# A change to a kernel

A Trainium2 kernel in Tile. Each change is traced through the code before it is run; then its result is given, and at the end why.

## The inputs

From the reference program:

~~~python
D_MODEL = 1024
BATCH = 1
SEQ = 1024
DEPTH = 2
HEAD_DIM = 64
N_HEADS_A = 8
N_HEADS_B = 8
N_KV_HEADS_B = 2
DILATED_BRANCHES = ((128, 1), (512, 4), (2048, 16))
WINDOW_B = 128
REL_BUCKETS = 32
REL_MAX_DIST = 1024
N_REL_HEADS = N_HEADS_A + N_HEADS_B
D_ATTN_IN = (3 * N_HEADS_A + N_HEADS_B + 2 * N_KV_HEADS_B) * HEAD_DIM
D_ATTN_OUT = (N_HEADS_A + N_HEADS_B) * HEAD_DIM
RWKV_HEAD = 64
RWKV_HEADS = D_MODEL // RWKV_HEAD
DECAY_LORA = 64
AAA_LORA = 64
GATE_LORA = 128
D_FF = 4 * D_MODEL
N_ATTN_LAYERS = (DEPTH + 1) // 2
N_RWKV_LAYERS = DEPTH // 2
NORM_EPS = 1e-6
GN_EPS = 64e-5
NEG_INF = -1e30
kernel_name = 'hybrid_dilated_swa_rwkv7_encoder'
F32 = jnp.float32
_drawn_inputs = setup_inputs
def setup_inputs(seed: int = 0) -> dict:
    key = jax.random.key(seed)
    ks = iter(jax.random.split(key, 40))
    def nrm(shape, scale):
        return scale * jax.random.normal(next(ks), shape, F32)
    NA, NR, D = N_ATTN_LAYERS, N_RWKV_LAYERS, D_MODEL
    return {
        'x': nrm((BATCH, SEQ, D), 1.0),
        'rel_table': nrm((REL_BUCKETS, N_REL_HEADS), 0.5),
        'norm_g': 1.0 + nrm((DEPTH, 4, D), 0.05),
        'attn_w_in': nrm((NA, D, D_ATTN_IN), D ** -0.5),
        'attn_sink': nrm((NA, N_HEADS_B), 0.5),
        'attn_w_out': nrm((NA, D_ATTN_OUT, D), D_ATTN_OUT ** -0.5),
        'rk_mu_prev': jax.random.uniform(next(ks), (NR, 6, D), F32, 0.0, 0.5),
        'rk_mu_next': jax.random.uniform(next(ks), (NR, 6, D), F32, 0.0, 0.5),
        'rk_w_r': nrm((NR, D, D), D ** -0.5),
        'rk_w_k': nrm((NR, D, D), D ** -0.5),
        'rk_w_v': nrm((NR, D, D), D ** -0.5),
        'rk_w_o': nrm((NR, D, D), D ** -0.5),
        'rk_k_k': 0.85 + nrm((NR, D), 0.05),
        'rk_k_a': 1.0 + nrm((NR, D), 0.05),
        'rk_r_k': nrm((NR, RWKV_HEADS, RWKV_HEAD), 0.1),
        'rk_gn_w': 1.0 + nrm((NR, D), 0.05),
        'rk_gn_b': nrm((NR, D), 0.02),
        'rk_w0': -2.0 + nrm((NR, 2, D), 1.0),
        'rk_w1': nrm((NR, 2, D, DECAY_LORA), D ** -0.5),
        'rk_w2': nrm((NR, 2, DECAY_LORA, D), 0.1 * DECAY_LORA ** -0.5),
        'rk_a0': nrm((NR, 2, D), 0.5),
        'rk_a1': nrm((NR, 2, D, AAA_LORA), D ** -0.5),
        'rk_a2': nrm((NR, 2, AAA_LORA, D), 0.5 * AAA_LORA ** -0.5),
        'rk_g1': nrm((NR, 2, D, GATE_LORA), D ** -0.5),
        'rk_g2': nrm((NR, 2, GATE_LORA, D), GATE_LORA ** -0.5),
        'mlp_w1': nrm((DEPTH, D, D_FF), D ** -0.5),
        'mlp_w2': nrm((DEPTH, D_FF, D), D_FF ** -0.5),
    }
def setup_inputs(seed=0):
    import zlib
    import numpy as np
    out = dict(_drawn_inputs(seed))
    spreads = {}
    factors = {'attn_sink': 8.0, 'rk_gn_b': 5.948, 'rk_w1': 5.927, 'rk_w2': 6.125}
    for name, (base, spread) in spreads.items():
        noise = np.random.default_rng([zlib.crc32(name.encode()), seed]).standard_normal(out[name].shape)
        drawn = base * np.exp(spread * noise) if base else spread * noise
        out[name] = __import__('jax').numpy.asarray(drawn.astype(out[name].dtype))
    for name, factor in factors.items():
        out[name] = (out[name] * factor).astype(out[name].dtype)
    return out
~~~

## The kernel

This version passes the check below. Parts that the changes do not touch are left out, as marked.

~~~python
import numpy as np
from contextlib import ExitStack
import concourse.bass as bass
import concourse.tile as tile
from concourse import mybir
F32 = mybir.dt.float32
F32R = mybir.dt.float32r
AF = mybir.ActivationFunctionType
ALU = mybir.AluOpType
AX = mybir.AxisListType
PSUM = bass.MemoryType.PSUM
DRAM = bass.MemoryType.DRAM
P = 128
T = 1024
D = 1024
FF = 4096
KT = D // P
# ... lines 18 to 20 left out
def fsl(i, n):
    return slice(i * n, (i + 1) * n)
class Ctx:
    pass
def setup_consts(tc, ctx, ap):
    nc = tc.nc
    g = Ctx()
    cp = ctx.enter_context(tc.tile_pool(name="consts", bufs=1))
# ... lines 29 to 42 left out
def norm_feed(tc, g, es, grow, put, bank=None):
    nc = tc.nc
    sp = es.enter_context(tc.tile_pool(name="nf", bufs=2, side="right"))
    if bank is None:
        pp = es.enter_context(tc.tile_pool(name="nfp", bufs=2, space=PSUM, side="right"))
        bank = lambda: pp.tile([P, 512], F32, tag="pt", name="pt")
    grow_t = sp.tile([P, D], F32, name="ngrow", bufs=1)
    nc.gpsimd.dma_start(out=grow_t, in_=grow.partition_broadcast(P))
    def feed(tt, h):
        un = sp.tile([P, D], F32, tag="un", name="un")
        ss = sp.tile([P, 1], F32, tag="ss", name="ss")
        nc.scalar.activation(un, h, AF.Square, scale=1.0 / 32, accum_out=ss)
        r = rstd_of(nc, g, sp, ss, "rs")
        nc.vector.scalar_tensor_tensor(out=un, in0=h, scalar=r, in1=grow_t, op0=ALU.mult, op1=ALU.mult)
# ... lines 57 to 62 left out
def split_u(tc, es, es_f, g, grow):
# ... lines 64 to 67 left out
    def put(tt, kts, ps):
        o = (slice(None), kts, fsl(tt, P))
        nc.scalar.activation(uhi[o], ps, AF.Copy)
# ... lines 71 to 76 left out
def split_w(nc, raw, hi, lo):
    nc.scalar.activation(hi, raw, AF.Copy)
# ... lines 79 to 86 left out
def factor(nc, term, blocks, x_tile, hi, lo, add, sub):
# ... lines 88 to 92 left out
    nc.scalar.activation(hi, x, AF.Copy)
    sub.tensor_tensor(out=lo, in0=x, in1=hi, op=ALU.subtract)
def mlp_u(tc, g, es_t, es_u, es_f, grow):
# ... lines 96 to 101 left out
    def put(tt, kts, ps):
        nc.scalar.activation(u[:, kts, fsl(tt, P)], ps, AF.Copy)
        if tt < 4 and kts.start == 0:
            hi, lo = (t[:, :, fsl(tt, P)] for t in r.t[2])
            nc.scalar.activation(hi, ps, AF.Copy)
# ... lines 107 to 126 left out
def mlp(tc, g, es_t, es_u, mu, mj, h_dram, w1, w2, grow, tail):
# ... lines 128 to 130 left out
    with ExitStack() as es:
        dp = es.enter_context(tc.tile_pool(name="m_hd", bufs=1, space=DRAM))
# ... lines 133 to 135 left out
        ps = [es.enter_context(tc.tile_pool(name=f"m_ps{i}", bufs=n, space=PSUM, side=s))
              for i, (n, s) in enumerate(((6, "left"), (2, "right")))]
# ... lines 138 to 167 left out
        hs, ch = {}, {}
        def run1(p, m, w):
            c = ch.setdefault(p, {})
# ... lines 171 to 175 left out
            if m in (2, 5):
                c[m] = p1.tile([P, 512], F32, tag=f"q{m}", name="q", bufs=2)
                nc.scalar.activation(c[m], bank, AF.Copy)
# ... lines 179 to 251 left out
        def take(m):
            for i, sign in Seven.TO[m]:
                for j in range(4):
                    a = acc[i][:, j]
                    if i not in begun:
                        nc.scalar.activation(a, banks[j], AF.Copy)
# ... lines 258 to 281 left out
        for s in range(cuts[-1], NP):
# ... lines 283 to 294 left out
            for h in range(2):
                for f in range(2):
                    for x, (hi, lo), e in ((w2s, t[1], pool), (hp, t[0], dve)):
                        x, hi, lo = x[s][:, f, fsl(h, 512)], hi[f][h], lo[f][h]
                        nc.scalar.activation(hi, x, AF.Copy)
# ... lines 300 to 302 left out
        rs = [p2t(n) for n in room[:2]]
        bk = {}
        def product(tt):
            bk[tt] = [pm() for _ in range(2)]
            n, o = tt // 4, fsl(tt % 4, P)
            for i, (a, b) in enumerate(fac):
                for f in range(2):
                    for h in range(2):
                        mm3(nc, bk[tt][h], a[0][f][n][:, o], a[1][f][n][:, o], b[0][f][h], b[1][f][h],
                            i + f == 0, i == len(fac) - 1 and f == 1)
        st = {}
        def sums(tt):
            if tt + 1 < TT:
                product(tt + 1)
            if tt >= 2:
                rs.append(p2t(room[tt % 4]))
            hr, sq = (rs[tt][:, i] for i in range(2))
# ... lines 320 to 322 left out
            for h in range(2):
                dve.tensor_tensor(out=y[h], in0=y[h], in1=bk[tt][h], op=ALU.add)
# ... lines 325 to 327 left out
        def residual(tt):
            hr, sq, y, r = st[tt]
            for h in range(2):
                o = fsl(h, 512)
                dve.scalar_tensor_tensor(out=sq[:, o], in0=y[h], scalar=r, in1=grow_t[:, o], op0=ALU.mult, op1=ALU.mult)
# ... lines 333 to 347 left out
def bias_tables(tc, es, ap, bd_a, bd_b):
    nc = tc.nc
    sp = es.enter_context(tc.tile_pool(name="bt", bufs=1))
    pp = es.enter_context(tc.tile_pool(name="btp", bufs=2, space=PSUM))
    dp = es.enter_context(tc.tile_pool(name="btd", bufs=1, space=DRAM))
    row = dp.tile([16, NA + WB], F32, name="bd_r")
    tab = sp.tile([33, 16], F32, name="tab")
# ... lines 355 to 357 left out
    oh = sp.tile([33, n], F32, name="oh")
    nc.sync.dma_start(out=oh, in_=ap["c_onehot"])
    st = sp.tile([16, n], F32, name="st")
    for c0 in range(0, n, 512):
        cn = min(512, n - c0)
        ps = pp.tile([P, 512], F32, tag="ps", name="ps")
# ... lines 364 to 366 left out
    for h in range(8):
        nc.sync.dma_start(out=bd_a[h], in_=row[h:h + 1, :NA].to_broadcast([P, NA]))
    for h in range(8):
        nc.sync.dma_start(out=bd_b[h], in_=row[8 + h:9 + h, NA:].to_broadcast([P, WB]))
def skew(bd, h, off, pitch, rows, cols):
    base = bd[h]
    return bass.AP(base.tensor, base.offset + off + rows - 1, [[pitch - 1, rows], [1, cols]])
def attention(tc, g, ap, ocd):
    nc = tc.nc
    with ExitStack() as es:
        dp = es.enter_context(tc.tile_pool(name="a_d", bufs=1, space=DRAM))
# ... lines 378 to 385 left out
        with ExitStack() as e2:
            pv = e2.enter_context(tc.tile_pool(name="a_v", bufs=1))
            pv2 = e2.enter_context(tc.tile_pool(name="a_v2", bufs=2))
# ... lines 389 to 396 left out
            for tt in range(TT):
                xt = pv2.tile([P, D], F32, tag="xt", name="xt", bufs=3)
                nc.sync.dma_start(out=xt, in_=ap["x"][fsl(tt, P), :])
                feed(tt, xt)
                vn = pv2.tile([P, VROW], F32, tag="vn", name="vn")
                for c0, cn in ((0, 384), (384, 256)):
                    ps = pp.tile([P, 512], F32, tag="ps", name="ps")
# ... lines 404 to 410 left out
        cp = es.enter_context(tc.tile_pool(name="a_c", bufs=2))
        qp = es.enter_context(tc.tile_pool(name="a_q", bufs=2))
        vp = es.enter_context(tc.tile_pool(name="a_vt", bufs=1))
        bp = es.enter_context(tc.tile_pool(name="a_b", bufs=2))
        sp = es.enter_context(tc.tile_pool(name="a_s", bufs=5))
# ... lines 416 to 430 left out
        def make_q(widx):
            qs = [qp.tile([P, T], F32R, tag=f"q{j}", name=f"q{j}") for j in range(2)]
            for half, ps in project(widx):
                for j in range(2):
                    a, b = fsl(j, HD), fsl(1 - j, HD)
                    o = qs[j][:, fsl(half, 512)]
                    nc.scalar.activation(o[a], ps[a], AF.Copy, scale=-0.125)
                    nc.vector.scalar_tensor_tensor(out=o[b], in0=ps[a], scalar=-0.125, in1=o[a],
                                                   op0=ALU.mult, op1=ALU.subtract)
            return qs
        def make_k(widx):
            ks = [qp.tile([P, T], F32R, tag=f"k{j}", name=f"k{j}") for j in range(2)]
            kl = [qp.tile([P, T], F32R, tag=f"kl{j}", name=f"kl{j}") for j in range(2)]
            for half, ps in project(widx):
                hs = fsl(half, 512)
                for j in range(2):
                    a, b = fsl(j, HD), fsl(1 - j, HD)
                    nc.scalar.activation(ks[j][a, hs], ps[a], AF.Copy)
                    nc.vector.tensor_tensor(out=kl[j][a, hs], in0=ps[a], in1=ks[j][a, hs], op=ALU.subtract)
                    nc.scalar.activation(ks[j][b, hs], ps[a], AF.Copy)
# ... lines 451 to 454 left out
        def banded(tiles, q, k, bias, vtile, vcols, mneg, sink=None, W=256):
            po = None
            for i, (qsl, ksl, blocks, boff) in enumerate(tiles):
# ... lines 458 to 463 left out
                s = sp.tile([P, W], F32, tag="S", name="S")
                nc.vector.tensor_tensor_reduce(out=s[:, :n], in0=ps[:, :n], in1=bias[:, boff:boff + n], scale=1.0,
                                               scalar=BIGNEG, op0=ALU.add, op1=ALU.min, accum_out=mneg[:, i:i + 1])
                if sink is not None:
# ... lines 468 to 471 left out
                st = sp.tile([P, W], F32, tag="ST", name="ST")
                for b in range(nb):
                    nc.tensor.transpose(pt[:, fsl(b, P)], s[:, fsl(b, P)], g.ident)
                nc.scalar.activation(st[:, :n], pt[:, :n], AF.Copy)
# ... lines 476 to 482 left out
        def normalise(po, j, n, out, dall):
# ... lines 484 to 487 left out
            nc.vector.tensor_tensor(out=out, in0=po[:, :n, o0:o0 + HD],
                                    in1=rec[:, :n].unsqueeze(2).to_broadcast([P, n, HD]), op=ALU.mult)
# ... lines 490 to 496 left out
        for pr in range(4):
# ... lines 498 to 514 left out
            qs = make_q(pr)
            ks = make_k(4 + pr)
            o1, o2, o3 = (op.tile([P, TT, 130], F32, tag=f"o{i}", name=f"o{i}") for i in (1, 2, 3))
            for j in range(2):
                h = 2 * pr + j
                q, k = qs[j], ks[j]
# ... lines 521 to 555 left out
            for w, o in zip(ws, os_):
                nc.vector.tensor_tensor(out=w, in0=w, in1=sm, op=ALU.mult)
            for i in range(3):
                e = nc.vector if i == 0 else nc.gpsimd
                for j in range(2):
                    e.tensor_tensor(out=os_[i][:, :, j], in0=os_[i][:, :, j],
                                    in1=ws[i][:, :, j].unsqueeze(2).to_broadcast([P, TT, HD]), op=ALU.mult)
# ... lines 563 to 573 left out
        nc.vector.tensor_scalar(out=nsk, in0=sk, scalar1=-1.0, scalar2=None, op0=ALU.mult)
# ... lines 575 to 579 left out
        for pr in range(4):
            qs = make_q(8 + pr)
# ... lines 582 to 584 left out
            for j in range(2):
# ... lines 586 to 591 left out
                for i0, po in banded(tb, qs[j], kb[kv], bb, vb, vcols, mneg, nsk[:, h:h + 1], 384):
# ... lines 593 to 597 left out
                    nc.vector.tensor_tensor(out=oc[:, sl, fsl(j, HD)], in0=po[:, :, o0:o0 + HD],
                                            in1=dall[:, sl].unsqueeze(2).to_broadcast([P, 4, HD]), op=ALU.mult)
            nc.sync.dma_start(out=ocd[4 + pr], in_=oc)
def mix_out(tc, g, layer, o_tile, w_dram, h_in, natural, sink):
    nc = tc.nc
    with ExitStack() as es:
# ... lines 604 to 619 left out
        def split(tt, hf):
# ... lines 621 to 627 left out
            nc.scalar.activation(oh[:, ks], src, AF.Copy)
# ... lines 629 to 649 left out
        for tt in range(TT):
# ... lines 651 to 663 left out
            if tt < lead:
                y, junk = junk, [ins[tt][0][:, fsl(i, 4)] for i in range(2)]
                for i in range(2):
                    nc.scalar.activation(y[i], banks[tt][i], AF.Copy)
# ... lines 668 to 671 left out
            for i in range(2):
                o = fsl(i, 512)
                nc.vector.scalar_tensor_tensor(out=sq[:, o], in0=y[i], scalar=r, in1=grow_t[:, o], op0=ALU.mult,
                                               op1=ALU.mult)
                nc.vector.tensor_tensor(out=hr[:, o], in0=hr[:, o], in1=sq[:, o], op=ALU.add)
            sink(tt, hr)
RC = 64
HC = 8
HT = RC * HC
XP = 2 * (65 + 2 * RC)
# ... lines 682 to 684 left out
def rwkv_u(tc, g, es, ap):
# ... lines 686 to 695 left out
    nc.gpsimd.tensor_scalar(out=r.c0, in0=r.c0, scalar1=-1.0, scalar2=1.0, op0=ALU.mult, op1=ALU.add)
    def put(tt, kts, ps):
        nc.scalar.activation(u[:, kts, 1 + tt * P:1 + tt * P + P], ps, AF.Copy)
    r.put = put
    return r
def rwkv_proj(tc, g, ap, ru, dr):
    nc = tc.nc
    with ExitStack() as es:
        u, mu, c0 = ru.u, ru.mu, ru.c0
        def pool(name, bufs, side="right", st=es, space=None):
            kw = {"space": space} if space else {"side": side}
            return st.enter_context(tc.tile_pool(name=name, bufs=bufs, reuse_waits="tile", **kw))
# ... lines 708 to 721 left out
        nc.gpsimd.tensor_scalar(out=oka, in0=par[:, KA_], scalar1=-1.0, scalar2=1.0, op0=ALU.mult, op1=ALU.add)
# ... lines 723 to 727 left out
        def e64(x):
            return x.rearrange("p (e c t) -> p e c t", c=2, t=RC)
        def mix(c, kt, half, p, tag, bufs):
            at = lambda k: u[:, kt, half * 512 + k:half * 512 + 512 + k]
            x = psd.get("x", p0).tile([P, 512], F32, tag="x", name="x")
            nc.scalar.activation(x, at(1), AF.Copy, scale=c0[:, c, kt:kt + 1])
            for i in range(2):
                nc.vector.scalar_tensor_tensor(out=x, in0=at(2 * i), scalar=mu[:, i, c, kt:kt + 1], in1=x,
                                               op0=ALU.mult, op1=ALU.add)
            xh = p.tile([P, 512], F32R, tag=tag + "h", name=tag + "h", bufs=bufs)
            xl = p.tile([P, 512], F32R, tag=tag + "l", name=tag + "l", bufs=bufs)
            nc.scalar.activation(xh, x, AF.Copy)
            nc.vector.tensor_tensor(out=xl, in0=x, in1=xh, op=ALU.subtract)
            return xh, xl
        def stream(x_of, w, cols, tags, done):
            n = (cols.stop - cols.start) // P
            banks = [psd.get(t, pp).tile([P, 512], F32, tag=t, name="mm") for t in tags]
            for kt in range(KT):
# ... lines 746 to 750 left out
                nc.scalar.activation(whi, wr, AF.Copy)
# ... lines 752 to 759 left out
        def together(*streams):
            while next(streams[0], streams) is not streams:
# ... lines 762 to 773 left out
        def quad(x, pr, half):
            return x[pr // 2][:, pr % 2, ..., fsl(half, 512)] if len(x[0].shape) == 3 else x[pr // 2][:, pr % 2, :, fsl(half, 512)]
        def r_done(half):
            def done(pr, ps):
                o = po.tile([P, 512], F32, tag="o", name="o")
                nc.scalar.activation(o, ps, AF.Copy)
                nc.sync.dma_start(out=quad(dr.rk, pr, half)[:, 0], in_=o)
            return done
        ks, kks = {}, {}
        def k_done(half):
            def done(pr, ps):
                ks[pr, half] = pa.tile([P, 512], F32, tag="k", name="k", bufs=8)
                nc.scalar.activation(ks[pr, half], ps, AF.Copy)
            return done
        def v_done(half):
            def done(pr, ps):
                y = po.tile([P, 512], F32, tag="y", name="y")
                nc.sync.dma_start(out=y, in_=quad(yb, pr, half))
                o = po.tile([P, 512], F32, tag="o", name="o")
                nc.scalar.activation(o, ps, AF.Copy)
                nc.sync.dma_start(out=quad(dr.v, pr, half), in_=o)
                nc.gpsimd.tensor_tensor(out=y, in0=y, in1=o, op=ALU.mult)
                nc.sync.dma_start(out=quad(dr.y, pr, half), in_=y)
            return done
        def hidden(c, i, half):
            tgt = (tw, ta)[i]
            hs = fsl(half, 512)
            def done(_, ps):
                th = ph.tile([P, 512], F32, tag="th", name="th")
                nc.scalar.activation(th, ps, AF.Tanh if i == 0 else AF.Copy)
# ... lines 804 to 829 left out
        class Side:
# ... lines 831 to 840 left out
            def step(self):
                self.run = [x for x in self.run if next(x, 0) is None]
                for x in (self.new.pop(0) if self.new else ()):
                    if next(x, 0) is None:
                        self.run.append(x)
                return bool(self.new or self.run)
            def norm(self, nh, pr):
# ... lines 848 to 852 left out
                rs = pa.tile([P, 4, 2], F32, tag="rs", name="rs")
                flat = rs.rearrange("p c h -> p (c h)")
                nc.vector.tensor_scalar(out=flat, in0=ps[:, 0:8], scalar1=1e-24, scalar2=None, op0=ALU.max)
                nc.gpsimd.tensor_tensor(out=flat, in0=flat, in1=g.mhalf.to_broadcast([P, 8]), op=ALU.pow)
                yield
                ps = sm()
                for c in range(4):
                    for h in range(2):
                        nc.tensor.matmul(ps[fsl(h, 64), fsl(c, P)], lhsT=rs[:, c, h:h + 1].to_broadcast([P, 64]), rhs=g.ident,
                                         start=True, stop=True)
                nc.vector.scalar_tensor_tensor(out=kk, in0=ks[pr, nh], scalar=par[:, KK_, pr:pr + 1], in1=ps,
                                               op0=ALU.mult, op1=ALU.mult)
                nc.sync.dma_start(out=quad(dr.rk, pr, nh)[:, 1], in_=kk)
            def unit(self, w, nh, pr, d):
# ... lines 867 to 871 left out
                if d == 0:
# ... lines 873 to 875 left out
                    nc.sync.dma_start(out=w.r, in_=quad(dr.rk, pr, nh)[:, 0])
                flat = pa.tile([P, HC * 65], F32, tag="cs", name="cs", bufs=2)
                cs = flat.rearrange("p (e c t) -> p e c t", e=4, c=2)
                xo = pa.tile([P, 4, 2, 2, RC], F32, tag="xo", name="xo", bufs=2)
# ... lines 880 to 887 left out
                nc.vector.tensor_tensor_scan(out=flat, data0=m65, data1=flat, initial=0.0, op0=ALU.mult, op1=ALU.add)
                nc.vector.scalar_tensor_tensor(out=an, in0=a, scalar=-1.0, in1=rev(e64(kk)), op0=ALU.mult, op1=ALU.mult)
                nc.vector.tensor_scalar(out=a, in0=a, scalar1=par[:, KA_, pr:pr + 1], scalar2=oka[:, pr:pr + 1],
                                        op0=ALU.mult, op1=ALU.add)
                nc.gpsimd.tensor_tensor(out=a, in0=a, in1=rev(e64(k)), op=ALU.mult)
# ... lines 893 to 900 left out
                nc.scalar.activation(o, ps, AF.Copy)
                nc.sync.dma_start(out=quad(dr.g[d], pr, nh), in_=o)
                yield
                kr = pa.tile([P, 512], F32, tag="kr", name="kr", bufs=2)
                nc.vector.scalar_tensor_tensor(out=e64(kr), in0=rev(a), scalar=par[:, RK_, pr:pr + 1], in1=e64(w.r),
                                               op0=ALU.mult, op1=ALU.mult)
                ps = sm("s1")
                sd.last = nc.tensor.matmul(ps, lhsT=blk, rhs=kr, start=True, stop=True).ins
                yield
                if d == 0:
                    w.y = pa.tile([P, 512], F32, tag="y", name="y")
                nc.vector.tensor_tensor(out=w.y if d == 0 else kr, in0=ps, in1=o, op=ALU.mult)
                if d == 1:
                    nc.gpsimd.tensor_tensor(out=w.y, in0=w.y, in1=kr, op=ALU.add)
                    nc.sync.dma_start(out=quad(yb, pr, nh), in_=w.y)
        yb = dr.yb
        with ExitStack() as es_h:
            ph = pool("r_h", 2, "left", es_h)
            psd.update({n: pool(f"r_p{n}", b, st=es_h, space=PSUM) for n, b in (("s0", 1), ("s1", 1), ("x", 2))})
            for half in range(2):
                together(main(0, 0, half, 0, r_done(half)), gate_hidden(5, half))
                together(main(0, 0, half, 1, r_done(half)), hidden(1, 0, half), hidden(4, 1, half))
            del psd["x"]
        with ExitStack() as es_a:
            pa = pool("r_a", 2, "left", es_a)
            psd.update({n: pool(f"r_p{n}a", c, st=es_a, space=PSUM) for n, c in (("s0", 3), ("s1", 1))})
            sd = Side()
            def beside(main, n):
                acc = 0
                while True:
                    with (tc.issue_after(sd.last) if sd.last is not None else ExitStack()):
                        if next(main, 0) is not None:
                            return
                    acc += n
                    while acc >= 1:
                        sd.step()
                        acc -= 1
            pace = (1, 1, 1, 1.5)
            for half in range(2):
                for part in range(2):
                    beside(main(2, 1, half, part, k_done(half)), pace[2 * half + part - 1])
                    sd.part(half, range(4 * part, 4 * part + 4))
            beside(main(3, 2, 0, 0, v_done(0)), pace[3])
            while sd.step():
                pass
        for half, part in ((0, 1), (1, 0), (1, 1)):
            for _ in main(3, 2, half, part, v_done(half)):
                pass
def rwkv_scan(tc, g, ap, dr, yd):
    nc = tc.nc
    NS = T // P
    NX = 4 * (65 + 2 * RC)
    with ExitStack() as es:
        def pool(name, bufs, side="right", space=None):
            kw = {"space": space} if space else {"side": side}
            return es.enter_context(tc.tile_pool(name=name, bufs=bufs, reuse_waits="tile", **kw))
        NQ = 9
        sl = {}
        def slots(side, *ns):
            for n in ns:
                sl[n] = pool(f"s_q{n}", 1, side)
        slots("right", 3, 4)
        t2 = pool("s_2", 2)
        hp = pool("s_h", 3)
        lp = pool("s_l", 1)
        slots("right", 5, 6, 7)
        cp = pool("s_c", 1, "left")
        t1 = pool("s_1", 1, "left")
        te = pool("s_e", 2, "left")
        ip = pool("s_i", 1, "left")
        slots("left", 0, 1, 2, 8)
        psC = pool("s_pc", 1, space=PSUM)
        psA = pool("s_pa", 2, space=PSUM)
        psB = pool("s_pb", 1, space=PSUM)
        consts = {}
        for n in ("ones64", "center", "amask"):
            consts[n] = cp.tile([P, P], F32, name=n)
            nc.sync.dma_start(out=consts[n], in_=ap["c_" + n])
        par = cp.tile([P, 2, KT], F32, name="par")
        nc.sync.dma_start(out=par, in_=ap["rk_par"][:, 3:5])
        GW_, GB_ = 0, 1
        gneps = cp.tile([P, 1], F32, name="gneps")
        nc.vector.memset(gneps, GN_EPS)
        dp = es.enter_context(tc.tile_pool(name="s_d", bufs=2, space=DRAM))
        hbd = [[t1.tile([P, P], F32, name=f"h{d}{i}") for i in range(2)] for d in range(4)]
# ... lines 986 to 991 stand in the diff
        bk = t1.tile([P, 4, 2, 2, RC], F32, name="bk")
        for j in range(2):
            nc.gpsimd.memset(bk[fsl(1 - j, 64), :, j], 0.0)
        def psa():
            return psA.tile([P, 512], F32, tag="A", name="A")
        def psb():
            return psB.tile([P, 512], F32, tag="B", name="B", bufs=1)
        def psl():
            return psB.tile([P, 512], F32, tag="L", name="L", bufs=1)
        def c64(x):
            return x.rearrange("p (c t) -> p c t", t=RC)
        def tokens(d, e, n):
            return slice(e * P, (e + n) * P) if d == 0 else slice((NS - e - n) * P, (NS - e) * P)
        def ordered(x, d):
            return (x if d == 0 else x[:, :, ::-1]).rearrange("p q (c t) -> p q c t", t=RC)
        def quad(x):
            return x.rearrange("p (q c) t -> p q c t", q=2)
        class Batch:
            def __init__(self, b):
                self.b, self.m, self.half = b, b // 2, b % 2
                self.slots = [Ctx() for _ in range(4)]
                self.xt = [None, None]
                self.nd = dp.tile([2, 32, 64, 64], F32, tag="nd", name="nd")
                self.xd = dp.tile([3, 2, 32, 32, 32], F32, tag="xd", name="xd")
        def prep(q, i):
# ... lines 1017 to 1023 stand in the diff
                x = te.tile([P, NX], F32, tag="x", name="x")
                nc.sync.dma_start(out=x, in_=dr.x[d][q.m][:, e, :])
                rk = te.tile([P, 2, 2, P], F32, tag="rk", name="rk")
                nc.sync.dma_start(out=rk, in_=dr.rk[q.m][:, :, :, tokens(d, e, 1)])
                cs = x[:, 0:260].rearrange("p (q c t) -> p q c t", q=2, c=2)
                a, kd = (x[:, 260:].rearrange("p (q k c t) -> p q k c t", q=2, k=2, c=2)[:, :, k] for k in range(2))
                ipr = te.tile([P, 4, RC], F32, tag="ipr", name="ipr", bufs=1)
                nc.scalar.activation(quad(ipr), cs[..., 1:65], AF.Exp, scale=KAPPA)
                nc.scalar.activation(cs, cs, AF.Exp, scale=-KAPPA)
                nc.gpsimd.tensor_copy(w.pc[d].rearrange("p (q c) -> p q c", q=2), cs[..., 64])
                zr = w.zr[d]
                nc.vector.tensor_tensor(out=quad(zr[:, :, 0]), in0=cs[..., 0:64], in1=ordered(rk[:, :, 1], d),
                                        op=ALU.mult)
                nc.vector.tensor_tensor(out=quad(zr[:, :, 1]), in0=cs[..., 1:65], in1=ordered(rk[:, :, 0], d),
# ... lines 1038 to 1044 stand in the diff
                    ps = psa()
# ... lines 1046 to 1054 stand in the diff
                    ps = psa()
                    for u in range(4):
                        nc.tensor.transpose(ps[:, fsl(u, RC)], bk[rows, u, j].rearrange("p a b -> p (a b)"),
                                            g.ident[rows, rows])
                    nc.scalar.activation(w.bn[d][:, :, j, :], c64(ps[:, 0:4 * RC]), AF.Copy)
                if d == 1:
# ... lines 1061 to 1067 stand in the diff
            for i in range(2):
                nc.sync.dma_start(out=nb[fsl(i, 64)], in_=q.nd.rearrange("j u s t -> (j u) s t")[:, fsl(i, 32), fsl(i, 32)])
            tmp = ip.tile([P, 512], F32, tag="xtmp", name="xtmp")
            yield
            for t in range(30, 0, -1):
                n = 31 - t
                tv = tmp[:, :t * n].rearrange("p (a b) -> p a b", b=n)
                nc.vector.tensor_tensor(out=tv, in0=nb[:, 0:t, t:t + 1].to_broadcast([P, t, n]),
                                        in1=nb[:, t:t + 1, t + 1:32].to_broadcast([P, t, n]), op=ALU.mult)
                li = nc.vector.tensor_tensor(out=nb[:, 0:t, t + 1:32], in0=nb[:, 0:t, t + 1:32], in1=tv, op=ALU.add)
                if t % 2 == 0:
                    yield
            q.inv = li
            nc.gpsimd.memset(nb.rearrange("p s t -> p (s t)")[:, ::33], 1.0)
            nc.sync.dma_start(out=q.xd[0:2].rearrange("i j u s t -> (i j u) s t"), in_=nb)
            for th in range(2):
                xbt = ip.tile([P, 512], F32, tag="xtmp", name="xbt")[0:64].rearrange("p (t s) -> p t s", s=32)
                nc.scalar.activation(xbt, nb[0:64, :, fsl(th, 16)].transpose([0, 2, 1]), AF.Copy)
                nc.sync.dma_start(out=q.xd[2].rearrange("j u t s -> (j u) t s")[:, fsl(th, 16)], in_=xbt)
            for hf in range(2):
                xt = q.xt[hf] = ip.tile([P, 16, 32], F32, tag="xt", name="xt", bufs=2)
                for j in range(2):
# ... lines 1090 to 1096 stand in the diff
        def post(q, i):
            e = 4 * q.half + i
            w, xt = q.slots[i], q.xt[i // 2]
            w.sv = lp.tile([P, 2, 4, 2, RC], F32, tag="sv", name="sv", bufs=3)
            sv = w.sv.rearrange("p d u j t -> p (d u) j t")
            ps = psb()
            for d in range(2):
                x = te.tile([P, 2, P], F32, tag="v", name="v")
                nc.sync.dma_start(out=x, in_=dr.v[q.m][:, :, tokens(d, e, 1)])
                if d == 1:
                    vr = te.tile([P, 2, P], F32, tag="v", name="vr")
                    nc.gpsimd.tensor_copy(vr, x[:, :, ::-1])
                    x = vr
                for u in range(4):
                    for j in range(2):
                        rows = fsl(j, 64)
                        nc.tensor.matmul(ps[rows, fsl(4 * d + u, RC)], lhsT=x[:, u // 2, fsl(u % 2, RC)],
                                         rhs=consts["center"][:, rows], start=True, stop=True)
            for j in range(2):
                nc.scalar.activation(sv[fsl(j, 64), :, j, :], c64(ps[fsl(j, 64)]), AF.Copy)
                nc.gpsimd.memset(sv[fsl(1 - j, 64), :, j, :], 0.0)
            yield
            af = w.af.rearrange("p d u j t -> p (d u) j t")
            ps = psb()
            psv = ps[:, 0:256].rearrange("p (u t) -> p u t", t=32)
            qs = ip.tile([P, 8, 32], F32, tag="qs", name="qs")
# ... lines 1123 to 1129 stand in the diff
                nc.scalar.activation(qs[r2], psv[r2], AF.Copy)
            yield
            ps = psb()
            psv = ps[:, 0:256].rearrange("p (u t) -> p u t", t=32)
# ... lines 1134 to 1143 stand in the diff
            w.ot = t2.tile([P, 2, 2, 2, RC], F32, tag="ot", name="ot")
            for c in range(2):
                for pr in range(2):
                    for d in range(2):
                        with tc.high_priority(600 if q.b == 0 and i == 0 else 50):
                            ci = 2 * pr + d
                            u = 2 * pr + c
                            zr, bn, af, pc, sv = w.zr[d][:, u], w.bn[d][:, u], w.af[:, d, u], w.pc[d], w.sv[:, d, u]
                            h = hs[ci]
                            ch = chs[ci]
                            last = q.half == 1 and i == 3 and c == 1
                            y = yst[ci]
# ... lines 1156 to 1174 stand in the diff
                                                     start=True, stop=True)
                                hn = hbd[ci][c]
                                if h is None:
                                    nc.vector.tensor_scalar(out=hn, in0=ch[:, 256:384], scalar1=pc[:, u:u + 1], scalar2=None,
                                                            op0=ALU.mult)
                                else:
                                    nc.vector.scalar_tensor_tensor(out=hn, in0=ch[:, 256:384], scalar=pc[:, u:u + 1], in1=hd,
# ... lines 1182 to 1194 stand in the diff
        def finish(q, i):
            e = 4 * q.half + i
            m = q.m
            w = q.slots[i]
            nat = [tokens(d, e, 1) for d in range(2)]
            gt = t2.tile([P, 2, 2, P], F32, tag="gt", name="gt", bufs=1)
            y = t2.tile([P, 2, 2, P], F32, tag="y", name="y", bufs=1)
            for d in range(2):
                nc.sync.dma_start(out=gt[:, d], in_=dr.g[d][m][:, :, nat[d]])
                nc.sync.dma_start(out=y[:, d], in_=(yh[m % 2] if q.half else dr.y[m])[:, :, nat[d]])
            ot = w.ot.rearrange("p d q c t -> p d q (c t)")
            sq = t2.tile([P, 2, 2, P], F32, tag="osq", name="osq", bufs=1)
            flat = sq.rearrange("p d q t -> p (d q t)")
            nc.scalar.activation(sq, ot, AF.Square)
            ps = psl()
            nc.tensor.matmul(ps, lhsT=consts["ones64"], rhs=flat, start=True, stop=True)
            yield
            nc.scalar.activation(flat, ps, AF.Ln, bias=gneps)
            nc.scalar.activation(flat, flat, AF.Exp, scale=-0.5)
            for pr in range(2):
                n = 2 * m + pr
                nc.vector.scalar_tensor_tensor(out=ot[:, :, pr], in0=ot[:, :, pr], scalar=par[:, GW_, n:n + 1],
                                               in1=sq[:, :, pr], op0=ALU.mult, op1=ALU.mult)
                nc.vector.scalar_tensor_tensor(out=gt[:, :, pr], in0=ot[:, :, pr], scalar=par[:, GB_, n:n + 1],
                                               in1=gt[:, :, pr], op0=ALU.add, op1=ALU.mult)
            nc.gpsimd.tensor_tensor(out=y, in0=y, in1=gt, op=ALU.add)
            for d in range(2):
                to = yd[2 * m:2 * m + 2, :, nat[d]].rearrange("q p t -> p q t") if q.half else yh[m % 2][:, :, nat[d]]
                nc.sync.dma_start(out=to, in_=y[:, d])
            yield
        yh = [dp.tile([P, 2, T], F32, name=f"yh{i}", bufs=1) for i in range(2)]
        class Bulk:
            def __init__(self):
                self.l = []
            def add(self, *gens):
                self.l.extend(gens)
            def step(self):
                while self.l:
                    if next(self.l[0], self) is not self:
                        return True
                    self.l.pop(0)
                return False
            def drain(self):
                while self.step():
                    pass
        def first(q):
            while q.xt[0] is None:
                next(q.gi)
                yield
        bs = [Batch(0)]
        b1, b2, b3 = Bulk(), Bulk(), Bulk()
        for i in range(4):
            b1.add(prep(bs[0], i))
        gi = invert(bs[0])
        with tc.high_priority(1500):
            b1.drain()
            for x in gi:
                if bs[0].xt[0] is not None:
                    break
        b1.add(post(bs[0], 0))
        b1.drain()
        for G in range(4, NQ - 1):
            if G % 4 == 0:
                bs.append(Batch(G // 4))
            b1.add(prep(bs[G // 4], G % 4))
        b1.drain()
        NB = KT
        hs = None
        for G in range(4 * NB):
            b, i = G // 4, G % 4
            q = bs[b]
            if i == 0 and b % 2 == 0:
                hs = [None] * 4
            g2 = G + NQ - 1
            if G == 0:
                q.gi = gi
            if i == 0 and b + 1 < NB:
                bn = bs[b + 1]
                bn.gi = invert(bn)
            if g2 < 4 * NB:
# ... lines 1275 to 1301 left out
def rwkv(tc, g, ap, es_u, ru, h_in, layer_out):
    with ExitStack() as es:
        dp = es.enter_context(tc.tile_pool(name="r_d", bufs=1, space=DRAM))
        dr = Ctx()
        quad = lambda n, *s: [dp.tile([P, *s], F32, name=f"{n}_{m}") for m in range(KT // 2)]
        dr.yb = quad("yb", 2, T)
        dr.x = [quad(f"x{d}", T // P, 2 * XP) for d in range(2)]
        dr.rk, dr.v, dr.y = quad("rk", 2, 2, T), quad("v", 2, T), quad("y", 2, T)
        dr.g = [quad(f"g{d}", 2, T) for d in range(2)]
# ... lines 1311 to 1378 left out
def trunk(tc, ap, out):
    nc = tc.nc
    rows = lambda a: a.rearrange("(t p) d -> p t d", p=P)
    with ExitStack() as es:
        g = setup_consts(tc, es, ap)
        dp = es.enter_context(tc.tile_pool(name="resid", bufs=1, space=DRAM))
# ... lines 1385 to 1412 left out
        layer_out(0, lambda tt: ocd[:, :, tt, :].rearrange("k p c -> p k c"), ap["w_out"], rows(ap["x"]), h[0], True, tail0)
        es_f.close()
        rwkv(tc, g, ap, es_r, ru, h[1], lambda o_tile: layer_out(
            1, o_tile, ap["w_o"], h[1], h[2], False,
            lambda bank: lambda tt, t: nc.sync.dma_start(out=rows(out)[:, tt, :], in_=t)))
# ... lines 1418 to 1430 left out
~~~

## The check

Each version is built for the chip and then run in the instruction-level simulator with its race detector on. The run must end, and the outputs must be finite and agree with the reference within bounds. A version can fail by a data race, a semaphore race, a deadlock, NaN or inf, wrong values, a read of memory that it has not written, or a refusal by the build. The simulator fills memory that was never written with NaN and refuses most reads of bytes that still belong to an earlier tile. Tile gives a tile its slot at its first write; tiles of one tag take their slots in the order in which the code first writes them, while other ready work may be reordered; a deadlock over slots is found when the kernel is built.

## Change 1, to the kernel above

~~~diff
--- before.py
+++ after.py
@@ -986,6 +986,8 @@
         yst = [t1.tile([P, 2, RC], F32, name=f"y{d}") for d in range(4)]
         for x in sum(hbd, []):
             nc.gpsimd.memset(x, 0.0)
+        for x in yst:
+            nc.gpsimd.memset(x, 0.0)
         chs = [psC.tile([P, 512], F32, name=f"c{d}") for d in range(4)]
         for x in chs:
             nc.vector.memset(x, 0.0)
@@ -1017,7 +1019,7 @@
             e = 4 * q.half + i
             w = q.slots[i]
             sp = sl[(0, 1, 2, 8, 3, 4, 5, 6, 7)[(4 * q.b + i) % NQ]]
-            w.af = sp.tile([P, 2, 4, 2, P], F32, tag="af", name="af")
+            w.af = sp.tile([P, 2, 4, 4, RC], F32, tag="af", name="af")
             w.zr, w.bn = ([sp.tile([P, 4, 2, RC], F32, tag=f"{n}{d}", name=f"{n}{d}") for d in range(2)] for n in ("zr", "bn"))
             w.pc = [sp.tile([P, 4], F32, tag=f"pc{d}", name=f"pc{d}") for d in range(2)]
             for d in range(2):
@@ -1038,7 +1040,7 @@
                                         op=ALU.mult)
                 for j in range(2):
                     rows = fsl(j, 64)
-                    nc.vector.tensor_tensor(out=quad(bk[rows, :, j, j]), in0=kd[rows], in1=quad(ipr[rows]), op=ALU.mult)
+                    nc.gpsimd.tensor_tensor(out=quad(bk[rows, :, j, j]), in0=kd[rows], in1=quad(ipr[rows]), op=ALU.mult)
                     nc.gpsimd.tensor_tensor(out=quad(bk[rows, :, j, 1 - j]), in0=a[rows], in1=quad(ipr[rows]), op=ALU.mult)
                 yield
                 for j in range(2):
@@ -1046,9 +1048,10 @@
                     for u in range(4):
                         nc.tensor.matmul(ps[:, fsl(u, P)], lhsT=bk[:, u, j].rearrange("p a b -> p (a b)"),
                                          rhs=zr[:, u].rearrange("p a b -> p (a b)"), start=True, stop=True)
-                    o = w.af[:, d, :, j, :]
-                    mask = consts["amask"].unsqueeze(1).to_broadcast([P, 4, P])
-                    nc.vector.tensor_tensor(out=o, in0=ps.rearrange("p (u t) -> p u t", t=P), in1=mask, op=ALU.mult)
+                    o = w.af[:, d, :, 1 - j:3 + j:1 + 2 * j, :]
+                    mask = consts["amask"].rearrange("p (a t) -> p a t", a=2).unsqueeze(1).to_broadcast([P, 4, 2, RC])
+                    nc.vector.tensor_tensor(out=o, in0=ps.rearrange("p (u a t) -> p u a t", a=2, t=RC), in1=mask,
+                                            op=ALU.mult)
                     yield
                 for j in range(2):
                     rows = fsl(j, 64)
@@ -1061,7 +1064,7 @@
                     afv = w.af.rearrange("p d c j t -> p (d c) j t")
                     for j in range(2):
                         nc.sync.dma_start(out=q.nd[j, fsl(i, 8)].transpose([1, 0, 2]),
-                                          in_=afv[fsl(1 - j, 64), :, j, 0:64])
+                                          in_=afv[fsl(1 - j, 64), :, 1 - j, :])
                 yield
         def invert(q):
             nb = ip.tile([P, 32, 32], F32, tag="nb", name="nb")
@@ -1090,7 +1093,7 @@
                     for i in (2 * hf, 2 * hf + 1):
                         afv = q.slots[i].af.rearrange("p d c j t -> p (d c) j t")
                         for k in range(2):
-                            nc.sync.dma_start(out=afv[fsl(2 - 2 * j + k, 32), :, j, fsl(k, 32)],
+                            nc.sync.dma_start(out=afv[fsl(2 - 2 * j + k, 32), :, 1 - j, fsl(k, 32)],
                                               in_=q.xd[k, j, fsl(i, 8)].transpose([1, 0, 2]))
                     nc.sync.dma_start(out=xt[fsl(2 - 2 * j, 32)], in_=q.xd[2, j, fsl(hf, 16)].transpose([1, 0, 2]))
                 yield
@@ -1123,7 +1126,7 @@
             for u in range(8):
                 for j in range(2):
                     r1, r2 = fsl(2 - 2 * j, 32), fsl(3 - 2 * j, 32)
-                    nc.tensor.matmul(psv[r2, u, :], lhsT=af[r1, u, j, 32:64], rhs=xt[r1, i % 2 * 8 + u, :], start=True,
+                    nc.tensor.matmul(psv[r2, u, :], lhsT=af[r1, u, 1 - j, 32:64], rhs=xt[r1, i % 2 * 8 + u, :], start=True,
                                      stop=True)
             for j in range(2):
                 r2 = fsl(3 - 2 * j, 32)
@@ -1134,10 +1137,10 @@
             for u in range(8):
                 for j in range(2):
                     r1, r2 = fsl(2 - 2 * j, 32), fsl(3 - 2 * j, 32)
-                    nc.tensor.matmul(psv[r1, u, :], lhsT=qs[r2, u, :], rhs=af[r2, u, j, 32:64], start=True, stop=True)
+                    nc.tensor.matmul(psv[r1, u, :], lhsT=qs[r2, u, :], rhs=af[r2, u, 1 - j, 32:64], start=True, stop=True)
             for j in range(2):
                 r1 = fsl(2 - 2 * j, 32)
-                nc.scalar.activation(af[r1, :, j, 32:64], psv[r1], AF.Copy)
+                nc.scalar.activation(af[r1, :, 1 - j, 32:64], psv[r1], AF.Copy)
             yield
         def scan(q, i, hs, side):
             w = q.slots[i]
@@ -1156,19 +1159,18 @@
                             if h is not None and not last:
                                 hd = hp.tile([P, P], F32, tag=f"hd{ci}", name=f"hd{ci}", bufs=1)
                                 nc.scalar.activation(hd, h, AF.Copy, scale=pc[:, u:u + 1])
-                            rs = [fsl(1 - j, 64) for j in range(2)]
-                            for j in range(2):
-                                nc.tensor.matmul(ch[rs[j], fsl(j, 64)], lhsT=af[:, j, 0:64], rhs=sv[:, j, :],
-                                                 start=True, stop=h is None)
+                            az = af[:, 0:2].rearrange("p j t -> p (j t)")
+                            nc.tensor.matmul(ch[:, 0:P], lhsT=az, rhs=sv.rearrange("p j t -> p (j t)"),
+                                             start=True, stop=h is None)
                             if h is not None:
                                 for j in range(2):
-                                    nc.tensor.matmul(ch[rs[j], fsl(j, 64)], lhsT=zr[:, 0, :], rhs=h[:, fsl(j, 64)],
+                                    nc.tensor.matmul(ch[fsl(1 - j, 64), fsl(j, 64)], lhsT=zr[:, 0, :], rhs=h[:, fsl(j, 64)],
                                                      start=False, stop=True)
-                            nc.scalar.activation(y.rearrange("p j t -> p (j t)"), ch[:, 0:P], AF.Copy)
-                            for j in range(2):
-                                nc.tensor.matmul(ch[rs[j], 192:256], lhsT=af[:, j, 0:64], rhs=y[:, j], start=True, stop=True)
-                            nc.vector.tensor_copy(sv[64:128, 0, :], ch[64:128, 192:256])
-                            nc.scalar.activation(sv[0:64, 1, :], ch[0:64, 192:256], AF.Copy)
+                            nc.scalar.activation(y[64:128, 0], ch[64:128, 0:64], AF.Copy)
+                            nc.scalar.activation(y[0:64, 1], ch[0:64, 64:128], AF.Copy)
+                            nc.tensor.matmul(ch[:, 384:512], lhsT=az, rhs=y.rearrange("p j t -> p (j t)"), start=True, stop=True)
+                            nc.vector.tensor_copy(sv[64:128, 0, :], ch[64:128, 384:448])
+                            nc.scalar.activation(sv[0:64, 1, :], ch[0:64, 448:512], AF.Copy)
                             if not last:
                                 for j in range(2):
                                     nc.tensor.matmul(ch[fsl(j, 64), 256 + 64 * j:320 + 64 * j], lhsT=bn[:, j, :], rhs=sv[:, j, :],
@@ -1182,13 +1184,10 @@
                                                                    op0=ALU.mult, op1=ALU.add)
                                 hs[ci] = hn
                             for j in range(2):
-                                nc.tensor.matmul(ch[fsl(j, 64), 128:192], lhsT=sv[:, j, :], rhs=af[:, j, 64:128],
+                                nc.tensor.matmul(ch[fsl(j, 64), 128:192], lhsT=sv[:, j, :], rhs=af[:, 2 + j, :],
                                                  start=True, stop=h is None)
                             if h is not None:
-                                for j in range(2):
-                                    rows = fsl(j, 64)
-                                    nc.tensor.matmul(ch[rows, 128:192], lhsT=h[:, rows], rhs=zr[:, 1, :], start=False,
-                                                     stop=True)
+                                nc.tensor.matmul(ch[:, 128:192], lhsT=h, rhs=zr[:, 1, :], start=False, stop=True)
                             o = w.ot[:, 0, pr, c, :] if d == 0 else w.ot[:, 1, pr, 1 - c, ::-1]
                             nc.scalar.activation(o, ch[:, 128:192], AF.Copy)
                         side()
~~~

### Trace

1. Hunks in order.
 - yst: four tiles `y0..y3` of [P,2,64] get a gpsimd memset to 0.
 - `w.af`: [P,2,4,2,128] becomes [P,2,4,4,64], with the same tag.
 - `bk[rows,:,j,j]` moves from vector to gpsimd.
 - The mask product writes four 64-wide blocks through a stepped slice.
 - The `nd` read, the `xd` write-back, the `post` matmuls and the `post` copy use block `1 - j`.
 - scan: merged matmuls into ch 0:128 and 384:512, two partial copies into y, sv read from 384:512, r block `2 + j`, and one merged h matmul.

2. yst and space. The tiles already existed in `t1`, and each has its own name and one slot. The memset only moves the first writer from ScalarE to GpSimd. It covers all 128 partitions and 128 columns. The af tile holds 2·4·2·128 = 2048 elements before and 2·4·4·64 = 2048 after. No space sum changes.

3. gpsimd product. `out=quad(bk[rows, :, j, j]), in0=kd[rows], in1=quad(ipr[rows])`: bk, x and ipr all lie in SBUF, so GpSimd may reach them. The line below it already uses the same shapes for `a`. Could the zero half of bk be disturbed? The memset clears `bk[fsl(1 - j, 64), :, j]`, and both products write rows `fsl(j,64)` of index j, so the zeros remain. ScalarE's `ipr` and the DMA into x reach GpSimd through Tile's tracked dependencies.

4. The slice `1 - j:3 + j:1 + 2 * j`. For j=0 it is 1:3:1, blocks 1 and 2. For j=1 it is 0:4:3, blocks 0 and 3. Source index a=0 holds columns 0:64 (z) and a=1 columns 64:128 (r). Thus z of head j sits in block 1-j and r of head j in block 2+j. All four blocks are written, with no collision.
 The j=1 output has free strides 256, 192 and 1 with counts 4, 2 and 64. That is three free dims; the ISA layout of the tensor_tensor form in the Trainium skill (DVE scalar operands) has three 3-D patterns, and an operand's partitions are counted separately from its later dims per its SBUF page. Input and mask are [P,4,2,64] too, the mask with step 0 over u, and ps is the single PSUM tensor input. Legal.

5. The inverse path. The old `nd` source was `j, 0:64`, the z part; the new one is `1 - j, :`, also 64 wide, so the [64,8,64] shape is kept. The xd write-back goes to `1 - j, fsl(k, 32)` on rows 64:128 for j=0 and 0:64 for j=1, as before. In `post` both matmuls take `1 - j, 32:64` and the copy returns to `1 - j, 32:64`. Every old z access printed has its counterpart.

6. What the rows mean. For j=0 bk puts kd in columns 0:64 and a in 64:128 of the stationary operand; for j=1 it is the reverse. Hence af rows `fsl(j,64)` are kd rows and rows `fsl(1-j,64)` are the inverted a rows. sv holds v in rows `fsl(j,64)` of head j and starts at zero in the others by `nc.gpsimd.memset(sv[fsl(1 - j, 64), :, j, :], 0.0)`.

7. First scan trip, h None. `az = af[:, 0:2]` is block 0 (z of j=1), then block 1 (z of j=0), contiguous 128 columns. Output rows 0:64 belong to j=1 and rows 64:128 to j=0. With moving columns ordered j=0, j=1, ch[64:128,0:64] is z0ᵀ·sv0 and ch[0:64,64:128] is z1ᵀ·sv1. These are the blocks that `rs[j], fsl(j,64)` named. The other two blocks hold cross-head products. Do those leak? The copies read only `ch[64:128, 0:64]` and `ch[0:64, 64:128]`. The old copy of all of ch 0:128 depended on zeros left by the start memset; it is gone, and y's other halves now get their zeros from step 2.

8. The second matmul: y head 0 is nonzero in rows 64:128 only, head 1 in rows 0:64 only. azᵀ·y puts head 0's wanted result at rows 64:128, columns 384:448, and head 1's at rows 0:64, columns 448:512. The sv copies read exactly those. Columns 384:512 were unused in the printed scan, and 256:384 keeps its own area, so the off-diagonal zeros of the state survive.

9. A middle trip, h present. The first matmul has start=True over all four quadrants, columns 0:128. The two zr·h matmuls have start=False, onto rows 64:128 columns 0:64 and rows 0:64 columns 64:128. Does another start=True in this bank fall between? In the PSUM page of the Trainium skill such a start clears bits over the bank and written quadrants; the next one printed is the 384:512 matmul, after the y copies. So the bits are set and both add. The off blocks receive no stop matmul, but last_mm acts as 0x0 there, and each quadrant does receive one.

10. The output group: head 0 starts rows 0:64, head 1 rows 64:128, in disjoint quadrants, so the second start does not clear the first's bits. Then `lhsT=h, rhs=zr[:, 1, :]` with start=False covers all 128 rows. The old pair used `h[:, rows]` with the full K=128; stacking those columns gives the same sums exactly. Operand `af[:, 2 + j, :]` is the r block of step 4.

11. The last trip, `last` true. X, y and sv run as before, the state update is skipped, and the output still uses the old h. `rs` is removed; no printed later line names it. Lines 1275 to 1301 are left out, but they drive generators.

12. Ordering. y: PE reads it, then ScalarE rewrites its halves next trip; Tile tracks this. ch: in the two sv copies VectorE reads rows 64:128 and ScalarE rows 0:64, different quadrants, as the old code did; Tile tracks the accesses to ch too. The PE cross products are finite, since every af and sv element is written before the matmul.

13. Slots: no new tile or tag, the order of tagged first writes is unchanged, and one op moves queue with producers on ScalarE and DMA only. No cycle appears.

14. Weighing: the riskiest access is the full-width `ch[:, 0:P]` matmul with its cross-head blocks; the diagonal-only copies plus the y memset close it. The one unsettled point is builder treatment of a start region wider than its continuations. A pass is expected.

Verdict before the run: it passes the check (chance of passing: 89 in 100).

### Result

The version passed the check.

## Why change 1 passed

A near version read memory that it had not written, or went out of bounds:

~~~text
RuntimeError: Attempt to read data for sbuf tensor y0_17480 (id: 3053) accessed memory that's potentially conflicting with
  - tw0_12544 (line 725, 
~~~

From that version to this one:

~~~diff
--- before.py
+++ after.py
@@ -987,4 +987,6 @@
         for x in sum(hbd, []):
             nc.gpsimd.memset(x, 0.0)
+        for x in yst:
+            nc.gpsimd.memset(x, 0.0)
         chs = [psC.tile([P, 512], F32, name=f"c{d}") for d in range(4)]
         for x in chs:
@@ -1039,5 +1041,5 @@
                 for j in range(2):
                     rows = fsl(j, 64)
-                    nc.vector.tensor_tensor(out=quad(bk[rows, :, j, j]), in0=kd[rows], in1=quad(ipr[rows]), op=ALU.mult)
+                    nc.gpsimd.tensor_tensor(out=quad(bk[rows, :, j, j]), in0=kd[rows], in1=quad(ipr[rows]), op=ALU.mult)
                     nc.gpsimd.tensor_tensor(out=quad(bk[rows, :, j, 1 - j]), in0=a[rows], in1=quad(ipr[rows]), op=ALU.mult)
                 yield
~~~

The weakest place is the full-width read `rhs=y.rearrange("p j t -> p (j t)")`. The new copies fill only `y[64:128, 0]` and `y[0:64, 1]`, yet the matmul takes all 128 rows of both halves. Before the change, one copy from `ch[:, 0:P]` wrote the whole of y on every trip, and its unused blocks carried zeros left by the memset of `chs`.

Now `for x in yst:` with `nc.gpsimd.memset(x, 0.0)` writes all four tiles once before the scan, and the partial copies never touch the other halves. The zeros also matter as values: each output block of the second matmul sums over all 128 rows, so anything there would add foreign products.

The near version lacked that memset. Its message names a read of `y0_17480` that conflicts with `tw0_12544`, an earlier tile's bytes, which fits halves of y that nobody had written. The other line that differs moves a product between engines and writes no y.

The cross-head blocks of `ch[:, 0:P]` and `ch[:, 384:512]` are computed but never copied. The rule that decides is the stated check: most reads of bytes that still belong to an earlier tile are refused, this matmul's read of y among them.

The trace in hindsight. The forecast was right. Step 7 decided it: it saw that the full copy of ch 0:128 was gone and that y's other halves get their zeros from the new memset; step 8 then used those zeros for the second product. Step 11's remark on the lines left out, "they drive generators", rested partly on unseen text. The result settles, for the build and simulator, step 14's doubt about a start region wider than its continuations; a run on a chip was not run.

To carry over. When a full-tile copy is narrowed to the useful blocks while a later matmul still reads the whole tile, check which line writes the remaining bytes before the first read, and that their value is zero where the product sums over them.
